# A change to a kernel

A Trainium2 kernel in raw Bass. Each change is traced through the code before it is run; then its result is given, and at the end why.

## The inputs

From the reference program:

~~~python
D_MODEL = 1024
BATCH = 1
SEQ = 256
DEPTH = 1
HEAD_DIM = 64
N_MOBA_HEADS = 8
N_FOX_HEADS = 8
MOBA_WIDTH = N_MOBA_HEADS * HEAD_DIM
FOX_WIDTH = N_FOX_HEADS * HEAD_DIM
MOBA_BLOCK = 256
MOBA_TOPK = 3
Q_CHUNK = 128
ROPE_THETA = 500000.0
ROPE_DIM = HEAD_DIM // 4
D_FF = 11 * D_MODEL // 4
CONV_WIDTH = 3
NORM_EPS = 1e-6
N_BRANCH = 2
NEG_INF = -1e30
IN_SPLITS = (MOBA_WIDTH, MOBA_WIDTH, MOBA_WIDTH, FOX_WIDTH, FOX_WIDTH, FOX_WIDTH, N_FOX_HEADS, N_BRANCH * D_MODEL)
IN_COLS = sum(IN_SPLITS)
HG_HEADS = 4
HG_DK = 128
HG_DV = 128
HG_WIDTH = HG_HEADS * HG_DV
SA_HEADS = 4
SA_DH = 64
SA_WIDTH = SA_HEADS * SA_DH
MEM_HEADS = 4
MEM_DH = 64
MEM_WIDTH = MEM_HEADS * MEM_DH
MIX_WIDTH = HG_WIDTH + SA_WIDTH + MEM_WIDTH
IDX_HEADS = 8
IDX_DH = 64
TOPK_MAX = 256
N_MEM = 256
D_FF_2 = -(-8 * D_MODEL // (3 * 256)) * 256
CHUNK = 64
Q_BLOCK = 128
EPS = 1e-6
IN_WIDTH = sum(IN_SIZES)
f32 = jnp.float32
_drawn_inputs = setup_inputs
def setup_inputs(seed=0):
    out = dict(first_inputs(seed))
    for name, value in second_inputs(seed + 1).items():
        if name != "x":
            out[name + "_2"] = value
    return out
def setup_inputs(seed=0):
    import zlib
    import numpy as np
    out = dict(_drawn_inputs(seed))
    spreads = {}
    factors = {'attn_norm_g': 3.549,
     'b_gate': 2.778,
     'moba_q_norm_g': 8.0,
     'moba_k_norm_g': 8.0,
     'fox_q_norm_g': 7.358,
     'fox_k_norm_g': 8.0,
     'ffn_norm_g': 3.018,
     'ffn_conv_b': 3.978,
     'norm_mix_2': 3.853,
     'norm_mem_2': 26.456,
     'norm_ffn_2': 13.374,
     'hg_out_gain_2': 24.698,
     'sa_q_gain_2': 193.725,
     'sa_k_gain_2': 182.107,
     'mem_q_gain_2': 27.622,
     'mem_k_gain_2': 34.664}
    for name, (base, spread) in spreads.items():
        noise = np.random.default_rng([zlib.crc32(name.encode()), seed]).standard_normal(out[name].shape)
        drawn = base * np.exp(spread * noise) if base else spread * noise
        out[name] = __import__('jax').numpy.asarray(drawn.astype(out[name].dtype))
    for name, factor in factors.items():
        out[name] = (out[name] * factor).astype(out[name].dtype)
    return out
~~~

## The kernel

This version passes the check below. Parts that the changes do not touch are left out, as marked.

~~~python
import numpy as np
from contextlib import ExitStack
import concourse.bass as bass
from concourse import mybir
from concourse.alu_op_type import AluOpType as ALU
ACT = mybir.ActivationFunctionType
AX = mybir.AxisListType
F32 = mybir.dt.float32
F32R = mybir.dt.float32r
P = 128
D = 1024
S = 256
T = S // P
# ... lines 14 to 16 left out
FT = DFF // P
CK = 2
PART = 2
PER = 4 * PART
CN = 512
RAW, SPLIT = 4, 8
FG = (0, 412, 824, 1234, 1646, 2056)
PAIRS = DFF // CN
# ... lines 25 to 36 left out
C_E8 = C_T8 + P
C_CS = C_E8 + P
C_END = C_CS + T * 16
# ... lines 40 to 274 left out
class Count:
    def __init__(self, known, sem):
        self.known, self.now, self.seen, self.sem, self.loop = known, {}, {}, sem, None
    def mark(self, ins, family, step, i=0):
# ... lines 279 to 282 left out
        if (family, step) not in self.seen:
# ... lines 284 to 286 left out
        else:
            base, per = self.seen[family, step]
            assert isinstance(i, int) and n == base + per * i, (family, step, n, base, per, i)
    def value(self, family, step, i=0):
        family = family.replace("free", "full")
        if self.known and (family, step) not in self.known:
            raise KeyError((family, step))
        base, per = self.known.get((family, step), (1, 0))
        return base + i * per if per else base
    def at(self, family, step, i=0):
        return self.sem(family), self.value(family, step, i)
    def enter(self):
        self.loop = (dict(self.now), [])
    def leave(self, times):
        was, steps = self.loop
        per = {f: n - was.get(f, 0) for f, n in self.now.items()}
        for f, s in steps:
            self.seen[f, s][1] = per[f]
        for f in self.now:
            self.now[f] = was.get(f, 0) + per[f] * times
        self.loop = None
def program(nc, dram, out, known):
# ... lines 309 to 311 left out
    def sem(name):
        if name not in sems:
            sems[name] = ctx.enter_context(nc.semaphore("s_" + name.replace(" ", "_")))
        return sems[name]
    cnt = Count(known, sem)
    done, at = cnt.mark, cnt.at
    with ctx:
        def sb(name, shape, dt=F32, where=ctx):
            return where.enter_context(nc.sbuf_tensor("b_" + name, shape, dt))
        raw = sb("raw", [P, RAW, CK, CN])
        whi = sb("whi", [P, SPLIT, CK, CN], F32R)
        wlo = sb("wlo", [P, SPLIT, CK, CN], F32R)
# ... lines 324 to 331 left out
        cst = sb("cst", [P, C_END])
        gain = sb("gain", [P, D])
        xn = sb("xn", [P, T, D])
# ... lines 335 to 342 left out
        rs = sb("rs", [P, 16 + 2 * len(NORMS)])
# ... lines 344 to 351 left out
        rp = sb("rp", [P, 4, T, 8, 8])
# ... lines 353 to 361 left out
        PT = [sb("PT", [P, 384], where=a1), rp.rearrange("p a t h d -> p (a t h d)")[:, 0:384]]
# ... lines 363 to 369 left out
        ones = rp.rearrange("p a t h d -> p (a t h d)")
        a1.close()
        a2 = ExitStack()
        ahi = sb("ahi", [P, FT, S], F32R, where=a2)
        alo = sb("alo", [P, FT, S], F32R, where=a2)
        y = sb("y", [P, 4, S], where=a2)
# ... lines 376 to 381 stand in the diff
        lflo = sb("lflo", [P, T, 512], F32R, where=a4)
        a4.close()
        logf = sb("logf", [P, T, 512], where=a3)
        vh = sb("vh", [P, T, 512], where=a3)
        hqT = sb("hqT", [P, 4, S], where=a3)
        hkT = sb("hkT", [P, 4, S], where=a3)
# ... lines 388 to 405 left out
        abs_q = xn[:, :, 512:1024]
# ... lines 407 to 413 left out
        PT2 = [xn[:, i, 512:1024] for i in range(2)]
        a3.close()
        acc = [[ctx.enter_context(nc.psum_tensor(f"acc{p}{t}", [P, 512], F32)) for t in range(T)] for p in range(2)]
        XX = ctx.enter_context(nc.psum_tensor("banks", [P, 4, 512], F32))
        X = [XX[:, n, :] for n in range(4)]
        ident = cst[:, C_ID:C_ID + P]
        NORMED = {"mkv": "mem", "qa": "x1", "ka": "x1", "wo1_0": "merged", "wo1_1": "merged", "s1": "ffn1",
# ... lines 421 to 426 stand in the diff
            c = 16 + 2 * NORMS.index(k)
            return slice(c, c + 2) if t is None else slice(c + t, c + t + 1)
        def first_head(g):
            return (20, 22, 16, 18)[g - 8] if g >= 8 else 2 * g
        def whole(g):
            return g in (8, 9)
        def pair_probs(g, i):
            if g >= 8:
                return Sm2[(g + 1) % 2][i]
            return Sm[i][:, :] if g % 2 else xn[:, i, 0:384]
# ... lines 437 to 441 left out
        def moved(name, t, i=0):
            return sem(f"acc{groups[name]['idx'] % 2}{t} free"), groups[name]["idx"] // 2 + 1 + i
        def leave(ins, name, t, i=0):
            done(ins, f"acc{groups[name]['idx'] % 2}{t} free", name, i)
        def sums(eng, name, t, i=0):
            g = groups[name]
            if t == 0:
                eng.wait_ge(sem("tile 0 summed"), g["idx"] + 1 + 2 * i)
            else:
                eng.wait_ge(sem("chunk used"), g["last"] + 1 + PER * i)
            return acc[g["idx"] % 2][t]
# ... lines 453 to 463 left out
        def _(pe):
            def claim(bank, step, i=0):
                v = cnt.value(f"bank{bank} full", step, i) - 1
                if not isinstance(v, int) or v > 0:
                    pe.wait_ge(sem(f"bank{bank} free"), v)
            def full(ins, bank, step, i=0):
                done(ins, f"bank{bank} full", step, i)
            def chunk(name, c, t, i=0):
                g = groups[name]
                hi, lo = lhs_of[g["lhs"]]
                p, turn, cols = g["idx"] % 2, g["idx"] // 2, g["n"]
                n = g["at"][c]
                nk = min(CK, g["kt"] - c * CK)
                if t == 0:
                    pe.wait_ge(sem("lo ready"), n + 1 + PER * i)
                if n == g["first"] and turn > 0:
                    pe.wait_ge(sem(f"acc{p}{t} free"), turn + i)
                if name in NORMED:
                    pe.wait_ge(*at(f"bank{2 * t + c // PART} free", f"{NORMED[name]}T"))
                if t == 0 and name[:2] == "br":
                    pe.wait_ge(*at("bank2 free", f"pv {g['k0'] + 2 * c + 1}"))
                if t == 0 and name[:2] == "wo" and g["lhs"] == "o":
                    pe.wait_ge(*(at(f"bank{OUT_BANK[2 * c]} free", f"out {2 * c}T") if c < 2 else
# ... lines 487 to 492 stand in the diff
                    first, last = n == g["first"] and k == 0, n == g["last"] and k == nk - 1
                    nc.tensor.matmul(o, a, wh, start=first, stop=False)
                    nc.tensor.matmul(o, b, wh, start=False, stop=False)
                    mm = nc.tensor.matmul(o, a, wl, start=False, stop=last)
                if t == T - 1:
                    mm.then_inc(sem("chunk used"), 1)
                elif n == g["last"]:
                    mm.then_inc(sem("tile 0 summed"), 1)
            def gemm(name, c=None, i=0):
                lastc = len(groups[name]["at"]) - 1
                for c in range(lastc + 1) if c is None else range(PART * c, min(PART * (c + 1), lastc + 1)):
                    for t in range(T):
                        chunk(name, c, t, i)
            def norm_T(k, b, tiles=range(T)):
                src = memx if k == "mem" else xn
                for t in tiles:
                    pe.wait_ge(*((sem(f"mem {t} {b} in"), 16) if k == "mem" else at("tokens scaled", f"{k} {t} {b}")))
                    claim(2 * t + b, f"{k}T")
                    for c in range(4):
                        mm = nc.tensor.transpose(X[2 * t + b][:, c * P:(c + 1) * P],
                                                 src[:, t, (4 * b + c) * P:(4 * b + c + 1) * P], ident)
                    full(mm, 2 * t + b, f"{k}T")
            def tok_T(src, step, ready, banks, blocks=4, first=0):
                pe.wait_ge(*ready)
                for b in range(0, blocks, 2):
                    bank = banks[b // 2]
                    claim(bank, step)
                    for c in range(2):
                        for t in range(T):
                            cols = slice((first + b + c) * P, (first + b + c + 1) * P)
                            mm = nc.tensor.transpose(X[bank][:, c * S + t * P:c * S + (t + 1) * P], src[:, t, cols],
                                                     ident)
                    full(mm, bank, step)
            def pair_scores(g):
# ... lines 527 to 535 left out
                rows = (slice(0, 64), slice(64, P))
                for t, c0, c1 in ((1, 0, S), (0, S, S + P)):
                    mm = [nc.tensor.matmul(X[i][:, c0:c1], qT[n][r, b, t * P:(t + 1) * P], kT[n][r, b, 0:c1 - c0],
                                           start=True, stop=not n) for i, r in enumerate(rows)]
                    if n:
                        mm = [nc.tensor.matmul(X[i][:, c0:c1], pick[r, 2 * b + i, :], c8[r, 0:c1 - c0],
# ... lines 542 to 544 left out
            def pair_T(g):
                pe.wait_ge(*at("probs ready", f"{g}"))
                for i in range(2):
                    claim(2 + i, f"probs {g}")
                    for c, to in enumerate((1, 2, 0)):
                        mm = nc.tensor.transpose(X[2 + i][:, to * P:(to + 1) * P],
                                                 pair_probs(g, i)[:, c * P:(c + 1) * P], ident)
                    full(mm, 2 + i, f"probs {g}")
            def pair_pv(g):
                for i in range(2):
                    pe.wait_ge(*at(f"bank{2 + i} free", f"probs {g}"))
                if g % 4 == 0:
                    pe.wait_ge(*moved("vb" if g else "va", 1))
# ... lines 558 to 562 left out
                for i in range(2):
                    mm = nc.tensor.matmul(o[i][:, P:S], v[i][:, 1, :], PT[i][:, S:S + P], start=False, stop=True)
                full(mm, 2, f"pv {g}")
            def mixed_scores(g):
# ... lines 567 to 572 left out
                rows, b = (slice(0, 64), slice(64, P)), g % 2
                q, k = (mqT[:, b], mkT[:, b]) if whole(g) else (sqkT[:, b], sqkT[:, 2 + b])
                for t, c0, n in pair_parts(g):
                    mm = [nc.tensor.matmul(X[i][:, c0:c0 + n], q[r, t * P:(t + 1) * P], k[r, 0:n], start=True, stop=True)
# ... lines 577 to 579 left out
            def mixed_T(g):
                pe.wait_ge(*at("mixed ready", f"{g}"))
                for i in range(2):
                    claim(2 + i, f"probs {g}")
                    for c, to in enumerate((0, 2, 1, 3) if whole(g) else (1, 2, 0)):
                        mm = nc.tensor.transpose(X[2 + i][:, to * P:(to + 1) * P],
                                                 pair_probs(g, i)[:, c * P:(c + 1) * P], ident)
                    full(mm, 2 + i, f"probs {g}")
            def mixed_pv(g):
                for i in range(2):
                    pe.wait_ge(*at(f"bank{2 + i} free", f"probs {g}"))
                for start, step in ((10, "sviq"), (8, "mkv")):
                    if g == start:
                        pe.wait_ge(*moved(step, 1))
                claim(2, f"pv {g}")
                o = [X[2][64 * i:64 * i + 64, :] for i in range(2)]
                h = 2 * (g % 2)
                v = [(mv if whole(g) else sv)[:, :, (h + i) * DH:(h + i + 1) * DH] for i in range(2)]
                c0 = 0 if whole(g) else P
                for i in range(2):
                    nc.tensor.matmul(o[i][:, 0:S], v[i][:, 0, :], PT2[i][:, 0:S], start=True, stop=False)
# ... lines 601 to 641 stand in the diff
            def act_T(i=0, short=""):
                for t in range(T):
                    pe.wait_ge(*(moved("s2", t) if short else moved("u2_0", t, i)))
                for b in range(1 if short else 2):
                    claim(b, f"a2{short}T", i)
                    for c in range(2):
                        for t in range(T):
                            mm = nc.tensor.transpose(X[b][:, c * S + t * P:c * S + (t + 1) * P],
                                                     utok[:, t, (2 * b + c) * P:(2 * b + c + 1) * P], ident)
                    full(mm, b, f"a2{short}T", i)
            def ffn2():
# ... lines 653 to 655 left out
                with pe.Fori(0, PAIRS - 1) as i:
                    cnt.enter()
# ... lines 658 to 677 left out
            def gain_column():
                pe.wait_ge(sem("mem gain row in"), 16)
                nc.tensor.transpose(acc[1][0][:, 0:KT], memg, ident[0:KT, 0:KT]).then_inc(sem("mem gain turned"), 1)
# ... lines 681 to 683 left out
            def merged_T(c, tiles=range(T)):
                for t in tiles:
# ... lines 686 to 688 left out
                    for b in range(4):
                        mm = nc.tensor.transpose(X[bank][:, b * P:(b + 1) * P],
# ... lines 691 to 727 left out
            def index(p):
                rows = (slice(0, 64), slice(64, P))
# ... lines 730 to 733 left out
                for t, c0, n in ((1, 0, S), (0, S, P)):
                    mm = [nc.tensor.matmul(X[i][:, c0:c0 + n], iqT[r, p, t * P:(t + 1) * P], ikT[r, 0:n],
# ... lines 736 to 738 left out
            def turn(name):
                src, banks, _ = TURN2[name]
                if name == "iq":
                    pe.wait_ge(*moved("iqb", 1))
                ready = {"hk": ("hgrn k", "0"), "hq": ("hgrn q", "0")}.get(name, ("heads ready", name))
                tok_T(src, f"{name}T", moved("sviq", 1) if name == "iq" else at(*ready), banks, 2 * len(banks))
                if name == "iq":
                    claim(2, "ikT")
                    for t in range(T):
                        mm = nc.tensor.transpose(X[2][:, t * P:(t + 1) * P], ikk[:, t, :], ident)
                    full(mm, 2, "ikT")
            def hgrn_decay(u):
                h, t = u // 2, u % 2
                pe.wait_ge(*at("log f split", "0"))
# ... lines 753 to 776 left out
            def hgrn_out(h):
                pe.wait_ge(*moved("hi", 1))
# ... lines 779 to 811 left out
        def _(sp):
# ... lines 813 to 884 left out
            for c in range(2):
                for t in range(T):
                    sp.wait_ge(*moved(f"d2_{c}", t))
# ... lines 888 to 891 left out
        def _(act):
            A = nc.scalar.activation
            act.dma_start(ident, dram["consts"][:, C_ID:C_ID + P]).then_inc(sem("identity in"), 16)
            act.dma_start(memg, dram["norm_mem_2"][0, :].rearrange("(k p) -> k p", p=P)).then_inc(sem("mem gain row in"), 16)
            nc.scalar.preload_act_table_set("natural_log_exp_and_others")
            def row(dst, name, family):
                act.dma_start(dst, dram[name][0, :].partition_broadcast(P)).then_inc(sem(family), 16)
            nxt = [0]
            def hi_one(n, i=0):
                c = chunks[n]
                if n > 0:
                    act.wait_ge(sem(f"raw {n % RAW} in"), 16 * (n // RAW + 1) + 16 * (PER // RAW) * i)
                if n in groups["s1"]["at"] + groups["s2"]["at"]:
                    act.wait_ge(sem(f"first rows {n % RAW} in"), 16 if n <= groups["s1"]["last"] else 32)
                if n >= SPLIT:
                    act.wait_ge(sem("chunk used"), n - SPLIT + 1 + PER * i)
                if c["w"] == "w_mem_kv_2":
                    for k in range(c["nk"]):
                        if n == 0:
                            act.wait_ge(sem("first rows in" if k == 0 else "raw 0 in"), 16)
                        ins = A(whi[:, n % SPLIT, k, 0:c["n"]], raw[:, n % RAW, k, 0:c["n"]], ACT.Copy,
                                scale=gcol[:, c["row"] // P + k:c["row"] // P + k + 1])
                else:
                    ins = A(whi[:, n % SPLIT, 0:c["nk"], 0:c["n"]], raw[:, n % RAW, 0:c["nk"], 0:c["n"]], ACT.Copy)
                ins.then_inc(sem("hi ready"), 1)
            def hi_to(n):
                while nxt[0] <= min(n, len(chunks) - 1):
                    hi_one(nxt[0])
                    nxt[0] += 1
# ... lines 921 to 937 left out
            def scaled(dst, a, func, k, t):
                return A(dst, a, func, scale=rs[:, rstd(k, t)])
# ... lines 940 to 955 left out
            def next_gain(k, name):
                act.wait_ge(*at("tokens scaled", f"{k} 1 1"))
                row(gain[:, :], name, "gain in")
            def heads_in(name, src, sqs, k, n=512, tiles=range(T)):
                last = {"qa": "mk", "ka": "qa", "qb": "ka", "kb": "qb", "mq": None, "sqk": "mq"}.get(name)
                if last and 0 in tiles:
                    act.wait_ge(*at("head squares", last))
# ... lines 963 to 968 left out
            def turned(dst, step, banks):
                columns = {"qb": (0, 0), "kb": (1, 1), "sqk": (2, 3), "mq": (4,)}.get(step)
                for n, b in enumerate(banks):
                    act.wait_ge(*at(f"bank{b} full", f"{step}T"))
                    block = X[b].rearrange("p (c t) -> p c t", t=S)
                    if columns:
                        act.wait_ge(*at("bank0 free", "vecT"))
# ... lines 976 to 996 left out
            def mixed_exps(g):
                act.wait_ge(*at("max ready", f"{g}"))
                if g == 8:
                    act.wait_ge(*at("tokens scaled", "x2 1 1"))
                elif g == 9:
                    act.wait_ge(*at("bank1 full", "index 3"))
                for i in range(2):
                    pr, j = pair_probs(g, i), first_head(g) + i
                    for t, c0, n in pair_parts(g):
                        src = X[i][:, c0:c0 + n] if whole(g) else pr[:, c0:c0 + n]
# ... lines 1007 to 1012 left out
            def mixed_scaled(g):
                act.wait_ge(*at("sum inverted", f"{g}"))
                for i in range(2):
                    pr, j = pair_probs(g, i), first_head(g) + i
                    for t, c0, n in pair_parts(g):
                        ins = A(pr[:, c0:c0 + n], pr[:, c0:c0 + n], ACT.Copy, scale=rc[:, j, t:t + 1])
# ... lines 1019 to 1023 left out
                    act.wait_ge(*at(f"bank{2 + i} full", f"probs {g}"))
                    done(A(PT2[i][:, 0:n], X[2 + i][:, 0:n], ACT.Copy), f"bank{2 + i} free", f"probs {g}")
            def mixed_pv_out(g):
                act.wait_ge(*at("bank2 full", f"pv {g}"))
                act.wait_ge(*at("index summed", "7"))
                done(A(ohi[:, pair_block(g), :], X[2][:, 0:S], ACT.Copy), "out hi", f"{g}")
# ... lines 1030 to 1090 stand in the diff
                first = groups["g2_0"]["first"]
                def gate_in(i=0, short=""):
                    name, n = ("s2", REST) if short else ("g2_0", CN)
                    if not short:
                        v = cnt.value("gate weighted", "2", i) - 1
                        act.wait_ge(sem("gate weighted"), v if known else 1)
                    for t in range(T):
                        a = sums(act, name, t, i)
                        scaled(gtok[:, t, 0:n], a[:, 0:n], ACT.Copy, "ffn2", t)
                        ins = scaled(ltok[:, t, 0:n], a[:, 0:n], ACT.Abs, "ffn2", t)
                        if short:
                            done(ins, "short gate in", f"{t}")
                        else:
                            leave(ins, name, t, i)
                def gate_log(i=0, short=""):
                    n = REST if short else CN
                    act.wait_ge(*(at("short gate in", "1") if short else moved("g2_0", 1, i)))
                    done(A(ltok[:, :, 0:n], ltok[:, :, 0:n], ACT.Exp, scale=-1.0), "gate exp", f"2{short}", i)
                    act.wait_ge(*at("gate exp", f"2{short}", i))
                    done(A(ltok[:, :, 0:n], ltok[:, :, 0:n], ACT.Ln, bias=1.0), "gate ln", f"2{short}", i)
                def sigmoid(i=0, short=""):
                    n = REST if short else CN
                    act.wait_ge(*at("gate log", f"2{short}", i))
                    done(A(etok[:, :, 0:n], etok[:, :, 0:n], ACT.Exp), "gate sigmoid", f"2{short}", i)
                def act_hi(i=0, short=""):
                    for b in range(1 if short else 2):
                        act.wait_ge(*at(f"bank{b} full", f"a2{short}T", i))
                        dst = ahi[:, FT - 2:FT, :] if short else ahi[:, bass.ds(4 * i + 2 * b, 2), :]
                        done(A(dst, X[b].rearrange("p (c t) -> p c t", t=S), ACT.Copy), "act hi", f"2{short} {b}", i)
# ... lines 1120 to 1142 left out
            def log_one_plus(name, buf):
                act.wait_ge(*moved(name, 1))
# ... lines 1145 to 1156 left out
            for kind, n, *rest in ORDER1["act"]:
# ... lines 1158 to 1167 left out
                elif kind == "decay sums":
                    act.wait_ge(*at("bank3 full", "decay sums"))
                    act.wait_ge(sem("decay rows cleared"), 1)
# ... lines 1171 to 1185 left out
                elif kind == "vectors":
                    act.wait_ge(*at("bank0 full", "vecT"))
# ... lines 1188 to 1192 left out
                elif kind == "gate log":
# ... lines 1194 to 1199 left out
                    cols = gates[:, :, gate_cols(g)]
                    part = sq[:, :, 0:cols.shape[2]]
                    act.wait_ge(*moved(n, 0))
# ... lines 1203 to 1208 left out
                elif kind == "mix":
                    cols = gates[:, :, gate_cols(n)]
# ... lines 1211 to 1335 left out
        def _(dve):
            V = nc.vector
            nxt = [0]
            def lo_one(n, i=0):
                c = chunks[n]
                dve.wait_ge(sem("hi ready"), n + 1 + PER * i)
                if c["w"] == "w_mem_kv_2":
                    for k in range(c["nk"]):
                        ins = V.scalar_tensor_tensor(wlo[:, n % SPLIT, k, 0:c["n"]], raw[:, n % RAW, k, 0:c["n"]],
                                                     gcol[:, c["row"] // P + k:c["row"] // P + k + 1],
                                                     whi[:, n % SPLIT, k, 0:c["n"]].bitcast(F32), ALU.mult, ALU.subtract)
                else:
                    ins = V.tensor_tensor(wlo[:, n % SPLIT, 0:c["nk"], 0:c["n"]], raw[:, n % RAW, 0:c["nk"], 0:c["n"]],
                                          whi[:, n % SPLIT, 0:c["nk"], 0:c["n"]].bitcast(F32), ALU.subtract)
                ins.then_inc(sem("lo ready"), 1)
            def lo_to(n):
                while nxt[0] <= min(n, len(chunks) - 1):
                    lo_one(nxt[0])
                    nxt[0] += 1
# ... lines 1355 to 1382 left out
            def residual(name, t):
                c = int(name[-1])
                a = sums(dve, name, t)
                cols = x[:, t, c * CN:(c + 1) * CN]
                leave(V.tensor_tensor(cols, a[:, :], cols, ALU.add), name, t)
            def norm_step(kind, k, *rest):
# ... lines 1389 to 1393 left out
                elif kind == "norm gain":
                    c, t = rest
                    ready = (sem("last gain in"), 16) if k == "ffn2" else gain_at({"ffn1": 2, "x2": 3}[k])
# ... lines 1397 to 1401 left out
            def head_squares(step, sqs, heads, width=DH, name=None):
                dve.wait_ge(*moved(name or step, 1))
# ... lines 1404 to 1409 left out
            def head_norm(step, src, heads, gains, width=DH, rope=False):
# ... lines 1411 to 1418 left out
                dve.wait_ge(*at("heads scaled", step))
                if step == "mk":
                    dve.wait_ge(sem("small in"), 16 * 4)
                for n, (h0, h1, g) in enumerate(gains):
                    part = view[:, :, h0:h1, :]
                    b = g.unsqueeze(1).unsqueeze(1).to_broadcast([P, T, h1 - h0, width])
                    ins = V.tensor_tensor(part, part, b, ALU.mult)
# ... lines 1426 to 1455 left out
            def mixed_max(g):
# ... lines 1457 to 1459 left out
                for i in range(2):
                    dve.wait_ge(*at(f"bank{i} full", f"scores {g}"))
                    pr, j = pair_probs(g, i), first_head(g) + i
                    if whole(g):
                        done(V.tensor_reduce(mx[:, j, :], X[i].rearrange("p (t n) -> p t n", t=T), AX.X, ALU.max),
                             "row max", f"{g} {i}")
                        continue
                    for t, c0, n in pair_parts(g):
                        ins = V.tensor_tensor_reduce(out=pr[:, c0:c0 + n], in0=X[i][:, c0:c0 + n],
                                                     in1=madd[:, c0:c0 + n], scale=1.0, scalar=FLOOR,
# ... lines 1470 to 1473 left out
                done(V.tensor_scalar(nm[:, two, :], mx[:, two, :], -DH ** -0.5, None, ALU.mult), "max ready", f"{g}")
            def mixed_divide(g):
                two = slice(first_head(g), first_head(g) + 2)
                for i in range(2):
                    dve.wait_ge(*(at(f"bank{i} free", f"scores {g}") if whole(g) else at("exps ready", f"{g}")))
                done(V.reciprocal(rc[:, two, :], sm[:, two, :]), "sum inverted", f"{g}")
            def mixed_low(g):
                dve.wait_ge(*at("out hi", f"{g}"))
# ... lines 1482 to 1490 stand in the diff
                        blk = FT - 2 if short else 4 * i + 2 * b
                        for lag in (1, 2):
                            for c in range(2):
                                step = f"{m}{short} {b} {c}"
# ... lines 1495 to 1537 stand in the diff
                first = groups["g2_0"]["first"]
                def gate_log(i=0, short=""):
                    n = REST if short else CN
                    dve.wait_ge(*at("gate ln", f"2{short}", i))
                    done(V.scalar_tensor_tensor(etok[:, :, 0:n], gtok[:, :, 0:n], 0.0, ltok[:, :, 0:n], ALU.min,
                                                ALU.subtract), "gate log", f"2{short}", i)
                def weigh(i=0, short=""):
                    n = REST if short else CN
                    dve.wait_ge(*at("gate sigmoid", f"2{short}", i))
                    done(V.tensor_tensor(etok[:, :, 0:n], gtok[:, :, 0:n], etok[:, :, 0:n], ALU.mult), "gate weighted",
                         f"2{short}", i)
                def product(i=0, short=""):
                    name, cols = ("s2", SHORT["u2"]) if short else ("u2_0", slice(0, CN))
                    n = cols.stop - cols.start
                    dve.wait_ge(*at("gate weighted", f"2{short}", i))
                    if not short:
                        for b in range(2):
                            v = cnt.value(f"bank{b} full", "a2T", i) - 1
                            dve.wait_ge(sem(f"bank{b} full"), v if known else 1)
                    for t in range(T):
                        a = sums(dve, name, t, i)
                        leave(V.scalar_tensor_tensor(utok[:, t, 0:n], a[:, cols], rs[:, rstd("ffn2", t)],
                                                     etok[:, t, 0:n], ALU.mult, ALU.mult), name, t, i)
                def act_lo(i=0, short=""):
                    for b in range(1 if short else 2):
                        dve.wait_ge(*at("act hi", f"2{short} {b}", i))
                        blks = slice(FT - 2, FT) if short else bass.ds(4 * i + 2 * b, 2)
                        done(V.tensor_tensor(alo[:, blks, :], X[b].rearrange("p (c t) -> p c t", t=S),
                                             ahi[:, blks, :].bitcast(F32), ALU.subtract), f"bank{b} free",
                             f"a2{short}T", i)
# ... lines 1568 to 1596 left out
            def merge(c, t):
                dve.wait_ge(*mixed((3 + c) * CN))
# ... lines 1599 to 1601 left out
            def merged(c, t):
                dve.wait_ge(*moved(f"brb{c}", t))
                dve.wait_ge(*moved(f"bra{c}", t))
                cols = xn[:, t, c * CN:(c + 1) * CN]
# ... lines 1606 to 1611 left out
            for kind, n, *rest in ORDER1["dve"]:
# ... lines 1613 to 1625 left out
                elif kind == "decay sums":
                    dve.wait_ge(*at("decay hi", "0"))
                    for row in (32, 96):
                        ins = V.scalar_tensor_tensor(c8[row:row + 8, :], X[3][0:8, 0:S], -1.0,
# ... lines 1630 to 1637 left out
                elif kind == "sums" and n == "fg0":
                    dve.wait_ge(sem("gate bias in"), 16)
                    bias = gates[:, 0, gate_cols(0)]
                    for t in reversed(range(T)):
                        a = sums(dve, n, t)
                        cols = gates[:, t, gate_cols(0)]
# ... lines 1644 to 1646 left out
                    dve.wait_ge(*moved("fg0", 0))
# ... lines 1648 to 1667 left out
                elif kind == "sums" and n[:3] == "bra":
                    c = int(n[3:])
                    dve.wait_ge(*mixed((c + 1) * CN))
# ... lines 1671 to 1692 left out
            def index(p):
                for i in range(2):
                    h = 2 * p + i
                    dve.wait_ge(*at(f"bank{i} free", f"index {p}"))
                    for t, c in halves:
                        if h == 0:
                            ins = V.tensor_scalar(sco[:, c], rel[0][:, c], iw[:, t, h:h + 1], None, ALU.mult)
                        else:
                            if t == 1:
                                dve.wait_ge(*at("index summed", f"{h - 1}"))
                            ins = V.scalar_tensor_tensor(sco[:, c], rel[i][:, c], iw[:, t, h:h + 1], sco[:, c],
# ... lines 1704 to 1723 left out
            def decayed(u):
# ... lines 1725 to 1736 left out
                if t == 0:
                    ins = V.tensor_tensor(kx[:, :], dec[:, 0, :], k, ALU.mult)
                else:
                    ins = V.tensor_tensor(qx[:, :], dec[:, 7, :], q, ALU.mult)
# ... lines 1741 to 1823 left out
        def _(pool):
            G = nc.gpsimd
            G.memset(ones, 1.0).then_inc(sem("ones set"), 1)
            def rope(name):
# ... lines 1828 to 1835 left out
                for n, (a, b) in enumerate(((x1, cos), (x2, sin), (x2, cos), (x1, sin))):
                    ins = G.tensor_tensor(rp[:, n], a, b, ALU.mult)
# ... lines 1838 to 1856 left out
def build(nc, known):
    dram = {n: nc.dram_tensor(f"in_{n}", s, F32, kind="ExternalInput").ap() for n, s in SHAPES.items()}
# ... lines 1859 to 1865 left out
    known = build(core(), {})
# ... lines 1867 to 1872 left out
~~~

## The check

Each version is built for the chip and then run in the instruction-level simulator with its race detector on. The run must end, and the outputs must be finite and agree with the reference within bounds. A version can fail by a data race, a semaphore race, a deadlock, NaN or inf, wrong values, a read of memory that it has not written, or a refusal by the build. The simulator fills memory that was never written with NaN and refuses most reads of bytes that still belong to an earlier tile.

## Change 1, to the kernel above

~~~diff
--- before.py
+++ after.py
@@ -376,6 +376,9 @@
         e = sb("e", [P, 4, S], where=a2)
         lg = sb("lg", [P, 4, S], where=a2)
         gtok, utok = xn[:, :, 0:CN], xn[:, :, CN:2 * CN]
+        gT = xn[:, 0, :].rearrange("p (c t) -> p c t", t=S)
+        scales = rp.rearrange("p a t h d -> p (a t h d)")[:, 0:S]
+        diagonal = rp.rearrange("p a t h d -> p (a t h d)")[:, S:2 * S].rearrange("p (t n) -> p t n", t=T)
         etok, ltok = [b.rearrange("p c t -> p (c t)").rearrange("p (t n) -> p t n", t=T) for b in (e, lg)]
         a2.close()
         a3, a4 = ExitStack(), ExitStack()
@@ -421,6 +424,7 @@
                   "hf": "x2", "hq": "x2", "s2": "ffn2"}
         SHORT = {"u1": slice(0, REST), "g1": slice(REST, 2 * REST), "g2": slice(0, REST), "u2": slice(REST, 2 * REST)}
         SUMMED = {"ffn1": "wo1_", "x2": "d1_", "ffn2": "wo2_"}
+        FEATURE_MAJOR = ("s1", "g1", "u1")
         SIDE = {"mem": (ohi, olo), "x1": (hhi, hlo), "ffn1": (ohi, olo), "x2": (hhi, hlo), "ffn2": (hhi, hlo)}
         lhs_of = {"h": (hhi, hlo), "o": (ohi, olo), "act": (ahi, alo)}
         def rstd(k, t=None):
@@ -487,6 +491,16 @@
                                  at("bank2 free", ("pv 11", "pv 9")[c - 2])))
                 for k in range(nk):
                     kk = g["k0"] + c * CK + k
+                    if name[:2] in FEATURE_MAJOR:
+                        for j in range(2):
+                            cols = slice((2 * t + j) * P, (2 * t + j + 1) * P)
+                            wh, wl = whi[:, n % SPLIT, k, cols], wlo[:, n % SPLIT, k, cols]
+                            o = acc[p][t][:, j * S:(j + 1) * S]
+                            first, last = n == g["first"] and k == j == 0, n == g["last"] and k == nk - 1 and j == 1
+                            nc.tensor.matmul(o, wh, hi[:, kk, :], start=first, stop=False)
+                            nc.tensor.matmul(o, wh, lo[:, kk, :], start=False, stop=False)
+                            mm = nc.tensor.matmul(o, wl, hi[:, kk, :], start=False, stop=last)
+                        continue
                     a, b = hi[:, kk, t * P:(t + 1) * P], lo[:, kk, t * P:(t + 1) * P]
                     wh, wl = whi[:, n % SPLIT, k, 0:cols], wlo[:, n % SPLIT, k, 0:cols]
                     o = acc[p][t][:, 0:cols]
@@ -601,41 +615,27 @@
                 for i in range(2):
                     mm = nc.tensor.matmul(o[i][:, c0:S], v[i][:, 1, :], PT2[i][:, S:S + S - c0], start=False, stop=True)
                 full(mm, 2, f"pv {g}")
-            def ffn_T(m, which, i=0, short=""):
-                src, base = (gtok, 0) if which == "g" else (utok, 2)
+            def scale_rows():
+                pe.wait_ge(*at("scale diagonal", "ffn1"))
+                claim(0, "scale rows")
                 for t in range(T):
-                    pe.wait_ge(*(moved(f"s{m}", t) if short else moved(f"{which}{m}_0", t, i)))
-                for b in range(1 if short else 2):
-                    step = f"{which}{m}{short}T"
-                    claim(base + b, step, i)
-                    for c in range(2):
-                        for t in range(T):
-                            mm = nc.tensor.transpose(X[base + b][:, c * S + t * P:c * S + (t + 1) * P],
-                                                     src[:, t, (2 * b + c) * P:(2 * b + c + 1) * P], ident)
-                    full(mm, base + b, step, i)
+                    mm = nc.tensor.matmul(X[0][:, t * P:(t + 1) * P], cst[:, C_E8:C_E8 + P], diagonal[:, t, :],
+                                          start=True, stop=True)
+                full(mm, 0, "scale rows")
             def ffn1():
                 gemm("g1_0", 0)
-                ffn_T(1, "g", short="s")
+                scale_rows()
                 gemm("g1_0", 1)
-                ffn_T(1, "u", short="s")
-                def pair(i, last):
-                    gemm("u1_0", 0, i)
-                    ffn_T(1, "g", i)
-                    gemm("u1_0", 1, i)
-                    if not last:
-                        gemm("g1_0", 0, i + 1)
-                    else:
-                        pe.wait_ge(*at("act split", "1", 0))
-                        gemm("d1_0", 0)
-                    ffn_T(1, "u", i)
-                    if not last:
-                        gemm("g1_0", 1, i + 1)
                 with pe.Fori(0, PAIRS - 1) as i:
                     cnt.enter()
-                    pair(i, False)
+                    gemm("u1_0", 0, i)
+                    gemm("u1_0", 1, i)
+                    gemm("g1_0", 0, i + 1)
+                    gemm("g1_0", 1, i + 1)
                 cnt.leave(PAIRS - 1)
-                pair(PAIRS - 1, True)
-                for c in range(1, -(-FT // (CK * PART))):
+                gemm("u1_0", 0, PAIRS - 1)
+                gemm("u1_0", 1, PAIRS - 1)
+                for c in range(-(-FT // (CK * PART))):
                     if c < PAIRS:
                         pe.wait_ge(*at("act split", "1", c))
                     gemm("d1_0", c)
@@ -1030,61 +1030,59 @@
             def ffn1():
                 m = 1
                 first = groups[f"g{m}_0"]["first"]
-                def move(which, i=0, short=""):
-                    name, cols = (f"s{m}", SHORT[f"{which}{m}"]) if short else (f"{which}{m}_0", slice(0, CN))
-                    n = cols.stop - cols.start
-                    dst, base = (gtok, 0) if which == "g" else (utok, 2)
-                    for t in range(T):
-                        a = sums(act, name, t, i)
-                        if not short and t == 0:
-                            for b in range(base, base + 2):
-                                v = cnt.value(f"bank{b} full", f"{which}{m}T", i) - 1
-                                act.wait_ge(sem(f"bank{b} full"), v if known else 1)
-                        ins = scaled(dst[:, t, 0:n], a[:, cols], ACT.Copy, f"ffn{m}", t)
-                        if not short or which == "u":
-                            leave(ins, name, t, i)
                 def gate_in(i=0, short=""):
                     v = cnt.value("act split", f"{m}{short}", i) - 1
                     if not isinstance(v, int) or v > 0:
                         act.wait_ge(sem("act split"), v)
                     for b in range(1 if short else 2):
-                        act.wait_ge(*at(f"bank{b} full", f"g{m}{short}T", i))
+                        act.wait_ge(*(moved(f"s{m}", 1) if short else moved(f"g{m}_0", b, i)))
                         blk = FT - 2 if short else 4 * i + 2 * b
                         for c in range(2):
-                            ins = A(y[:, 2 * b + c, :], X[b][:, c * S:(c + 1) * S], ACT.Identity,
+                            ins = A(y[:, 2 * b + c, :], gT[:, 2 * b + c, :], ACT.Identity,
                                     bias=vT[:, bass.ds(blk + c + 3 * FT, 1)],
                                     scale=vT[:, bass.ds(blk + c + 2 * FT, 1)])
                         done(ins, "gate in", f"{m}{short} {b}", i)
-                def finish(i=0, short=""):
+                def gate_log(i=0, short=""):
                     n = 2 if short else 4
-                    act.wait_ge(*at(f"bank{0 if short else 1} free", f"g{m}{short}T", i))
+                    act.wait_ge(*at("gate convolved", f"{m}{short}", i))
                     done(A(lg[:, 0:n, :], y[:, 0:n, :], ACT.Abs), "gate abs", f"{m}{short}", i)
                     act.wait_ge(*at("gate abs", f"{m}{short}", i))
                     done(A(lg[:, 0:n, :], lg[:, 0:n, :], ACT.Exp, scale=-1.0), "gate exp", f"{m}{short}", i)
                     act.wait_ge(*at("gate exp", f"{m}{short}", i))
                     done(A(lg[:, 0:n, :], lg[:, 0:n, :], ACT.Ln, bias=1.0), "gate ln", f"{m}{short}", i)
+                def sigmoid(i=0, short=""):
+                    n = 2 if short else 4
                     act.wait_ge(*at("gate log", f"{m}{short}", i))
                     done(A(e[:, 0:n, :], e[:, 0:n, :], ACT.Exp), "gate sigmoid", f"{m}{short}", i)
+                def act_hi(i=0, short=""):
+                    n = 2 if short else 4
                     act.wait_ge(*at("act ready", f"{m}{short}", i))
                     dst = ahi[:, FT - 2:FT, :] if short else ahi[:, bass.ds(4 * i, 4), :]
                     done(A(dst, y[:, 0:n, :], ACT.Copy), "act hi", f"{m}{short}", i)
+                act.wait_ge(*at("bank0 full", "scale rows"))
+                done(A(scales, X[0][:, 0:S], ACT.Copy), "bank0 free", "scale rows")
                 hi_to(first + PART - 1)
-                move("g", short="s")
-                move("u", short="s")
+                gate_in(short="s")
+                hi_to(first + 2 * PART - 1)
+                gate_log(short="s")
                 hi_to(first + 3 * PART - 1)
-                gate_in(short="s")
+                sigmoid(short="s")
+                act_hi(short="s")
                 hi_to(first + 4 * PART - 1)
-                finish(short="s")
                 with act.Fori(0, PAIRS) as i:
                     cnt.enter()
-                    move("g", i)
-                    for n in range(PER, PER + 2 * PART):
-                        hi_one(first + n, i)
+                    hi_one(first + PER, i)
                     gate_in(i)
-                    for n in range(PER + 2 * PART, 2 * PER):
-                        hi_one(first + n, i)
-                    move("u", i)
-                    finish(i)
+                    hi_one(first + PER + 1, i)
+                    hi_one(first + PER + 2, i)
+                    hi_one(first + PER + 3, i)
+                    gate_log(i)
+                    hi_one(first + PER + 4, i)
+                    hi_one(first + PER + 5, i)
+                    sigmoid(i)
+                    hi_one(first + PER + 6, i)
+                    hi_one(first + PER + 7, i)
+                    act_hi(i)
                 cnt.leave(PAIRS)
                 nxt[0] = first + PER + PER * PAIRS
             def ffn2():
@@ -1482,9 +1480,28 @@
                 blk = pair_block(g)
                 done(V.tensor_tensor(olo[:, blk, :], X[2][:, 0:S], ohi[:, blk, :].bitcast(F32), ALU.subtract),
                      "bank2 free", f"pv {g}")
+            def scale_diagonal():
+                for t in range(T):
+                    ins = V.tensor_scalar(diagonal[:, t, :], ident, rs[:, rstd("ffn1", t)], 0.125, ALU.mult, ALU.mult)
+                done(ins, "scale diagonal", "ffn1")
             def ffn1():
+                scale_diagonal()
                 m = 1
                 first = groups[f"g{m}_0"]["first"]
+                def row_scale(n):
+                    return scales.unsqueeze(1).to_broadcast([P, n, S])
+                def scale(i=0, short=""):
+                    v = cnt.value("gate convolved", f"{m}{short}", i) - 1
+                    if not isinstance(v, int) or v > 0:
+                        dve.wait_ge(sem("gate convolved"), v)
+                    if short:
+                        dve.wait_ge(*at("bank0 free", "scale rows"))
+                    for b in range(1 if short else 2):
+                        name, t = (f"s{m}", 1) if short else (f"g{m}_0", b)
+                        a = sums(dve, name, t, i)
+                        ins = V.tensor_tensor(gT[:, 2 * b:2 * b + 2, :], a.rearrange("p (c t) -> p c t", t=S),
+                                              row_scale(2), ALU.mult)
+                        leave(ins, name, t, i)
                 def conv(i=0, short=""):
                     for b in range(1 if short else 2):
                         dve.wait_ge(*at("gate in", f"{m}{short} {b}", i))
@@ -1495,43 +1512,63 @@
                                 if lag == 2:
                                     dve.wait_ge(*at("tap added", step, i))
                                 ins = V.scalar_tensor_tensor(
-                                    y[:, 2 * b + c, lag:S], X[b][:, c * S:(c + 1) * S - lag],
+                                    y[:, 2 * b + c, lag:S], gT[:, 2 * b + c, 0:S - lag],
                                     vT[:, bass.ds(blk + c + (2 - lag) * FT, 1)], y[:, 2 * b + c, lag:S],
                                     ALU.mult, ALU.add)
                                 if lag == 1:
                                     done(ins, "tap added", step, i)
-                        done(ins, f"bank{b} free", f"g{m}{short}T", i)
-                def finish(i=0, short=""):
+                    done(ins, "gate convolved", f"{m}{short}", i)
+                def gate_log(i=0, short=""):
                     n = 2 if short else 4
                     step = f"{m}{short}"
                     dve.wait_ge(*at("gate ln", step, i))
                     done(V.scalar_tensor_tensor(e[:, 0:n, :], y[:, 0:n, :], 0.0, lg[:, 0:n, :], ALU.min,
                                                 ALU.subtract), "gate log", step, i)
+                def product(i=0, short=""):
+                    n = 2 if short else 4
+                    step = f"{m}{short}"
                     dve.wait_ge(*at("gate log", step, i))
                     for b in range(n // 2):
-                        dve.wait_ge(*at(f"bank{2 + b} full", f"u{m}{short}T", i))
-                        done(V.tensor_tensor(y[:, 2 * b:2 * b + 2, :], y[:, 2 * b:2 * b + 2, :],
-                                             X[2 + b].rearrange("p (c t) -> p c t", t=S), ALU.mult),
-                             f"bank{2 + b} free", f"u{m}{short}T", i)
-                    dve.wait_ge(*at(f"bank{1 + n // 2} free", f"u{m}{short}T", i))
+                        name, t = (f"s{m}", 0) if short else (f"u{m}_0", b)
+                        a = sums(dve, name, t, i)
+                        leave(V.tensor_tensor(y[:, 2 * b:2 * b + 2, :], y[:, 2 * b:2 * b + 2, :],
+                                              a.rearrange("p (c t) -> p c t", t=S), ALU.mult), name, t, i)
                     dve.wait_ge(*at("gate sigmoid", step, i))
+                    done(V.tensor_tensor(e[:, 0:n, :], e[:, 0:n, :], row_scale(n), ALU.mult), "gate weighted", step, i)
+                    dve.wait_ge(*at("gate weighted", step, i))
+                    dve.wait_ge(*moved(name, t, i))
                     done(V.tensor_tensor(y[:, 0:n, :], y[:, 0:n, :], e[:, 0:n, :], ALU.mult), "act ready", step, i)
+                def act_lo(i=0, short=""):
+                    n = 2 if short else 4
+                    step = f"{m}{short}"
                     dve.wait_ge(*at("act hi", step, i))
                     blks = slice(FT - 2, FT) if short else bass.ds(4 * i, 4)
                     done(V.tensor_tensor(alo[:, blks, :], y[:, 0:n, :], ahi[:, blks, :].bitcast(F32), ALU.subtract),
                          "act split", step, i)
+                lo_to(first + PART - 1)
+                scale(short="s")
+                lo_to(first + 2 * PART - 1)
+                conv(short="s")
+                gate_log(short="s")
+                product(short="s")
                 lo_to(first + 3 * PART - 1)
-                conv(short="s")
+                act_lo(short="s")
                 lo_to(first + 4 * PART - 1)
-                finish(short="s")
                 with dve.Fori(0, PAIRS) as i:
                     cnt.enter()
-                    for n in range(PER, PER + 2 * PART):
-                        lo_one(first + n, i)
+                    scale(i)
+                    lo_one(first + PER, i)
+                    lo_one(first + PER + 1, i)
                     conv(i)
-                    for n in range(PER + 2 * PART, 2 * PER):
-                        lo_one(first + n, i)
-                    finish(i)
+                    lo_one(first + PER + 2, i)
+                    lo_one(first + PER + 3, i)
+                    gate_log(i)
+                    lo_one(first + PER + 4, i)
+                    lo_one(first + PER + 5, i)
+                    product(i)
+                    lo_one(first + PER + 6, i)
+                    lo_one(first + PER + 7, i)
+                    act_lo(i)
                 cnt.leave(PAIRS)
                 nxt[0] = first + PER + PER * PAIRS
             def ffn2():
~~~

### Trace

1. The hunks in order.
- Aliases: `gT` over `xn[:, 0, :]` as 4 blocks of 256; `scales` over `rp` columns 0:256; `diagonal` over `rp` columns 256:512.
- `FEATURE_MAJOR = ("s1", "g1", "u1")`.
- `chunk`: for those groups the weights become the stationary operand and `hi[:, kk, :]`, `lo[:, kk, :]` the moving one; bank `acc[p][t]` holds two 256-column halves.
- PE `ffn1`: `ffn_T` goes, `scale_rows` (bank 0) comes, and the loop becomes u1, u1, g1, g1.
- ACT `ffn1`: `move` goes; bank 0 is copied to `scales`; `gate_in` reads `gT`.
- DVE: `scale_diagonal`, `scale`, conv from `gT`, `product` straight from `acc`; new family "gate convolved", and "gate weighted" also used by step 1.

2. Shapes in `chunk`. Stationary `whi[:, n % SPLIT, k, cols]` is 128 by 128 and moving `hi[:, kk, :]` is 128 by 256. Output `acc[p][t][:, j*S:(j+1)*S]` is 256 fp32 columns, so two halves fill one 2 KiB bank. Operands are F32R pairs as before, and the sum has the same three products. Legal.

3. Does the second half lose its accumulation? `start` is true only for the first chunk with `k == j == 0`. The Trainium skill's PSUM page says that such a matmul clears the written bits of the whole bank on its quadrants, and a later one without the flag overwrites where the bit is clear. The half j=1 first overwrites, then accumulates. The last matmul in program order is j=1 of the last k, where the semaphore increment sits. Closed.

4. Which data does t now mean? Formerly t selected tokens, `hi[:, kk, t * P:(t + 1) * P]`. Now t selects weight columns `(2 * t + j) * P`, and each t reads all 256 tokens. The waits for the moving operand must therefore cover both token tiles already at t=0.

5. For "s1" the wait is `if name in NORMED: pe.wait_ge(*at(f"bank{2 * t + c // PART} free", f"{NORMED[name]}T"))`, with `NORMED["s1"]` equal to "ffn1". `norm_T` puts token tile t, half b, into `X[2 * t + b]`: tile 0 in banks 0 and 1, tile 1 in banks 2 and 3. The trips by hand:
- c=0, t=0: waits bank 0; reads `hi` blocks 0 and 1, tokens 0:256. Tokens 128:256 come from bank 2, not waited for.
- c=0, t=1: waits bank 2, after the t=0 matmuls have been issued.
- c=2, t=0: waits bank 1; reads blocks 4 and 5, tokens 128:256 from bank 3, not waited for.
- c=3, t=1: waits bank 3; by then all is covered.

6. Does another wait on that path cover tile 1? At t=0 the others are "lo ready" at n + 1 and `acc{p}{t} free`. The first counts weight chunks. The second is an earlier group's evacuation. The "wo" and "br" waits do not apply to s1. PE's own transposes into bank 2 being earlier on PE says nothing of the copies that other engines make from bank 2 to the side tensors. "lo ready" could order them only if the DVE issued that weight low part after the tile-1 side copies. With `SPLIT` 8, `hi_one` for chunk n needs "chunk used" only n - 7, so s1's first weights may be split before the norm; `ORDER1`, which places them, is left out. On the printed lines, the t=0 matmuls read `ohi` and `olo` columns 128:256 with no wait on their writers.

7. For g1 and u1 the same reads follow s1's c=2, t=1 wait on bank 3 in PE order, so they are covered. The gap lies in s1 alone.

8. Next, `scale_rows`. `diagonal[:, t, :]` is `ident` times rstd times 0.125, and the stationary is the `C_E8` block. The block's contents are left out; the factor 0.125 fits a block of eights, giving each token's rstd on every partition. Bank 0 is claimed and freed through ACT's copy. `scale_diagonal` reads `rs` on DVE with no wait of its own; formerly ACT read that column in `move`. The writer of `rs` is in left-out lines, so this remains open.

9. Order on ACT. `act.wait_ge(*at("bank0 full", "scale rows"))` stands before `hi_to(first + PART - 1)`. PE issues `scale_rows` after `gemm("g1_0", 0)`, which is chunks first and first + 1, each waiting for "lo ready", hence for ACT's "hi ready". If `nxt` on ACT is not yet past first + 1 at entry, ACT waits for PE, PE for DVE, DVE for ACT: a cycle. Of PE's work `hi_one(first + 1)` needs only "chunk used" at first - 6, before s1 begins, so earlier calls could have done it. Those calls are left out; a deadlock is possible, not shown. In either case s1's matmuls come first on PE.

10. `gT` reuse. DVE `scale(i)` waits for the previous "gate convolved", and conv itself waited for "gate in", so ACT's reads and DVE's taps have finished. The first write to `xn` follows `sums` of s1, t=1, i.e. "chunk used", behind all of PE's transposes of `xn`. Closed.

11. `acc` release. s1 tile 1 leaves in `scale`, tile 0 in `product`; g1 leaves both in `scale`, u1 both in `product`. One release per bank per turn, as `turn + i` expects. SHORT puts u in columns 0:256 (t=0) and g in 256:512 (t=1), which matches. Closed.

12. `y`, `e`, `lg`. `gate_in` waits for the previous "act split". `product` waits "gate log" before changing `y`, "gate sigmoid" before `e`, and "gate weighted" plus `moved(name, t, i)` before the last multiply. `act_hi` waits "act ready". In ffn2 `cnt.value("gate weighted", "2", i) - 1` counts from the new total, so the shared family stays consistent. Closed.

13. `scales` overlaps `PT[1]` in `rp`. The first write, ACT's copy, follows PE's `scale_rows`, behind the pair matmuls that read `PT[1]` on PE. Closed.

14. Weighing. The unchanged NORMED wait still names one token tile per t, while the new matmuls read both. That leaves reads of `ohi` and `olo` unordered with their writers, and it is met at s1's first chunk. Only an unseen DVE order could hide it, and it would have to cover bank 3 at c=2 too. The ACT cycle of step 9 is later and depends on left-out calls; the `rs` read is also open and of the race kind. The forecast is a data race.

Verdict before the run: it fails with a data race (chance of passing: 17 in 100).

### Result

The version failed with a data race.

~~~text
RaceCondition: Single-core race (core 0)
WRITE(b_olo) without proper synchronization with prior op READ(b_olo) which is PE instruction #1003, but this WRITE is only synchronized with PE instructions through #998.
Prior Instruction I-1321 :  PE Matmult out=[dt.float32@acc00_set+256:[[512, 128], [1, 256]]] in=[dt.float32r@b_olo_set:[[2048, 128], [1, 256]], dt.float32r@b_whi_set+128:[[8192, 128], [1, 128]]] start_tensor_calc=False stop_tensor_calc=False tile_size=(128, 128) tile_position=(0, 0) 
Current Instruction I-6284 : DVE TensorTensor wait:S[s_feature_hi]>=9 out=[dt.float32r@b_olo_set+128:[[2048, 128], [256, 4], [1, 128]]] in=[dt.float32@banks_set+1024:[[2048, 128], [1, 512]], dt.float32@b_ohi_set+128:[[2048, 128], [256, 4], [1, 128]]] op=AluOpType.subtract  update:S[s_bank2_free]++1
~~~

## Trying a fix

Step 5 found it. The DVE write of `b_olo` from bank 2 (`banks_set+1024`), synchronized only through PE #998, is the tile-1 side copy. PE #1003 read `b_olo` columns 0:256 for `acc00`. Both tiles need waits. The patch also removes the possible ACT cycle of step 9.

~~~diff
--- before.py
+++ after.py
@@ -484,5 +484,6 @@
                     pe.wait_ge(sem(f"acc{p}{t} free"), turn + i)
                 if name in NORMED:
-                    pe.wait_ge(*at(f"bank{2 * t + c // PART} free", f"{NORMED[name]}T"))
+                    for tile in range(T) if name[:2] in FEATURE_MAJOR else (t,):
+                        pe.wait_ge(*at(f"bank{2 * tile + c // PART} free", f"{NORMED[name]}T"))
                 if t == 0 and name[:2] == "br":
                     pe.wait_ge(*at("bank2 free", f"pv {g['k0'] + 2 * c + 1}"))
@@ -1060,7 +1061,7 @@
                     dst = ahi[:, FT - 2:FT, :] if short else ahi[:, bass.ds(4 * i, 4), :]
                     done(A(dst, y[:, 0:n, :], ACT.Copy), "act hi", f"{m}{short}", i)
+                hi_to(first + PART - 1)
                 act.wait_ge(*at("bank0 full", "scale rows"))
                 done(A(scales, X[0][:, 0:S], ACT.Copy), "bank0 free", "scale rows")
-                hi_to(first + PART - 1)
                 gate_in(short="s")
                 hi_to(first + 2 * PART - 1)
~~~

Before each s1 chunk PE now waits for both tiles of its half: banks 0 and 2, then 1 and 3. The t=1 trip already needed the second count, so a new cycle would arise only if that count depended on what PE issues from the t=0 matmuls up to the t=1 trip. Of PE's work, moving `hi_to` ahead needs only chunks used before s1, and it does nothing if they are already split. The main remaining risk is that `scale_diagonal` reads `rs`, whose writer is left out, without a wait of its own. Wrong values from the unseen `C_E8` block are another. Chance of passing: 66 in 100.

The patched version passed the check.

The run confirms that the tile-1 wait removes the reported race; the patched version was not run on a chip. The patch cures the fault and keeps the feature-major form. It gives up issuing the t=0 matmuls of an s1 chunk before the tile-1 low parts are written, which their new reads rule out anyway. The moved `hi_to` rests on a guess at left-out calls, and no run tested it alone, so the cycle is not proven.

## Why change 1 failed

The rule that decides the case, that engines run in parallel and synchronize only through semaphores, is on the Trainium skill's page "Trainium Architecture — The Big Picture". Before the change, `hi[:, kk, t * P:(t + 1) * P]` read just the token tile that the wait named. On a chip the new read could multiply stale `olo`, so this is a real fault.

The trace in hindsight. Steps 4 to 6 decided it, and they hold. The message settles step 6's doubt whether "lo ready" hides the gap: it does not. Step 9 named a possible cycle through ACT's wait placed before `hi_to(first + PART - 1)`. It rested on left-out calls. The patched version puts that call first, so it lacks the cycle, though no run shows that the failing version had it. Step 8's open `rs` read stands in lines that the repair leaves alone; the passing run reported no race there. The contents of `C_E8`, which step 8 guessed to be eights, stay unprinted. Step 13 closed the overlap with `PT[1]` too early. `PT[1]` is `rp` columns 0:384 and `diagonal` is columns 256:512, so the DVE's `scale_diagonal` writes part of those bytes before ACT's copy, and its printed lines hold no wait. The order against PE's reads of `PT[1]` must then come from left-out lines; the passing run reported no race there.

To carry over. When a matmul's operands swap roles so that the tile index selects weight columns instead of tokens, recount which token tiles each matmul reads and check that the waits before it, directly or through other waits, order it after the writers of all of them.
